# A change to a kernel

A Trainium2 kernel in raw Bass. Each change is traced through the code before it is run; then its result is given, and at the end why.

## The inputs

From the reference program:

~~~python
D_MODEL = 1024
BATCH = 1
SEQ = 256
DEPTH = 2
NSA_HEADS = 8
NSA_GROUPS = 2
NSA_HPG = NSA_HEADS // NSA_GROUPS
NSA_DK = 64
NSA_DV = 64
CMP_BLOCK = 32
CMP_STRIDE = 16
SLC_BLOCK = 64
N_SELECT = 16
WINDOW = 512
MLA_HEADS = 8
MLA_NOPE = 64
MLA_ROPE = 32
MLA_V = 64
MLA_Q_RANK = 384
MLA_KV_RANK = 256
ROPE_THETA = 10000.0
D_FF = 2816
N_MOD = 9
Q_BLOCK = 128
NORM_EPS = 1e-6
IN_SPLITS = (
    NSA_HEADS * NSA_DK,
    NSA_GROUPS * NSA_DK,
    NSA_GROUPS * NSA_DV,
    NSA_GROUPS * NSA_DK,
    NSA_GROUPS * NSA_DV,
    NSA_GROUPS * NSA_DK,
    NSA_GROUPS * NSA_DV,
    3 * NSA_HEADS,
    MLA_Q_RANK,
    MLA_KV_RANK,
    MLA_ROPE,
    2 * D_MODEL,
)
IN_TOTAL = sum(IN_SPLITS)
N_MIXERS = 2
N_A_LAYERS = (DEPTH + 1) // 2
N_B_LAYERS = DEPTH // 2
RMS_EPS = 1e-6
LRU_WIDTH = D_MODEL
LRU_HEADS = 4
LRU_BLOCK = LRU_WIDTH // LRU_HEADS
CONV_WIDTH = 4
LRU_C = 8.0
RWKV_HEAD = 64
RWKV_HEADS = D_MODEL // RWKV_HEAD
DECAY_LORA = 64
AAA_LORA = 64
GATE_LORA = 128
def setup_inputs(seed=0):
    out = dict(first_inputs(seed))
    for name, value in second_inputs(seed + 1).items():
        if name != "x":
            out[name + "_2"] = value
    return out
def setup_inputs(seed=0):
    import zlib
    import numpy as np
    out = dict(_drawn_inputs(seed))
    spreads = {}
    factors = {'cmpk_pe': 3.374,
     'mla_q_norm': 8.0,
     'mla_kv_norm': 5.332,
     'a_conv_b_2': 2.81,
     'a_gate_b_2': 8.0,
     'b_w1_2': 8.0,
     'b_w2_2': 8.0,
     'b_a0_2': 2.907,
     'b_a1_2': 2.999,
     'b_a2_2': 3.08,
     'b_gn_b_2': 33.685,
     'a_b_in_2': 3.126,
     'b_gn_g_2': 2.667}
    for name, (base, spread) in spreads.items():
        noise = np.random.default_rng([zlib.crc32(name.encode()), seed]).standard_normal(out[name].shape)
        drawn = base * np.exp(spread * noise) if base else spread * noise
        out[name] = __import__('jax').numpy.asarray(drawn.astype(out[name].dtype))
    for name, factor in factors.items():
        out[name] = (out[name] * factor).astype(out[name].dtype)
    return out
~~~

## The kernel

This version passes the check below. Parts that the changes do not touch are left out, as marked.

~~~python
import numpy as np
import concourse.bass as bass
from concourse import mybir
from contextlib import ExitStack
F32 = mybir.dt.float32
F32R = mybir.dt.float32r
ALU = mybir.AluOpType
ACT = mybir.ActivationFunctionType
AX = mybir.AxisListType
P = 128
D = 1024
S = 256
KD = D // P
QT = S // P
DEPTH = 2
# ... lines 16 to 19 left out
GROUPS = 2
HPG = HEADS // GROUPS
# ... lines 22 to 26 left out
QH = NOPE + ROPE
# ... lines 28 to 45 left out
HEAP = 112 * 256
TILES = 8
CW = TILES * P
# ... lines 49 to 65 left out
    turn = np.zeros((P, S))
# ... lines 67 to 110 left out
class Halves:
# ... lines 112 to 114 left out
        return self.both[:, i]
# ... lines 116 to 122 stand in the diff
          "kk_a": "kk", "key_copied": "key_tok", "key_swapped": "key_tok", "exp_before": "exp_plus", "inv_t_copied": "y_inv"}
# ... lines 124 to 127 left out
def t_bank(n, q):
# ... lines 129 to 134 stand in the diff
    def __init__(self, nc, ctx, seen):
# ... lines 136 to 143 left out
    def did(self, name, key, also=(), by=1):
        kind = "bank_filled" if name.endswith("_raw") else SHARED.get(name, name)
        self.counts[kind] = self.counts.get(kind, 0) + by
        for event in ((name, key), *also):
            assert event not in self.events, event
            self.events[event] = (kind, self.counts[kind], self.taken)
        return self.sem(kind), by
    def of(self, name, key):
        if self.seen is None:
            return self.sem("first_writing"), 1
        sem, count, taken = self.seen[(name, key)]
        if (name, key) in self.events:
            taken = self.events[(name, key)][2]
        if not self.fixed:
            self.taken = max(self.taken, taken)
        return self.sem(sem), count
def program(nc, dram, out, seen, stream):
    ctx = ExitStack()
    with ctx:
        led = Ledger(nc, ctx, seen)
        did, of = led.did, led.of
        order = []
        kinds, split_no = [], {}
        def ahead(taken):
            free, taken = taken % 1 > 0, int(taken)
# ... lines 169 to 190 left out
        consts = sb("consts", [P, CONST_W])
# ... lines 192 to 197 stand in the diff
        nmax = sb("nmax", [P, 4, HPG])
# ... lines 199 to 205 left out
        heap = sb("heap", [P, HEAP])
        free = [0]
        def take(n):
            free[0] += n
            assert free[0] <= HEAP, free
            return heap[:, free[0] - n:free[0]]
# ... lines 212 to 226 left out
        latent_cols = take((KQ + KKV) * S)
        latent_n = latent_cols.rearrange("p (k t) -> p k t", t=S)
        cmp_prob_t = latent_cols[:, 0:GROUPS * HPG * P].rearrange("p (g j k q) -> p g j k q", g=GROUPS, j=HPG, k=1)
# ... lines 230 to 235 stand in the diff
        key_tok = take(QT * 2 * ROPE).rearrange("p (t c) -> p t c", t=QT)
        kcc = take(CMP_STRIDE)
# ... lines 238 to 243 stand in the diff
        gu = scores[:, :, :, :].rearrange("p a (b m) t -> p (a b) m t", m=2)
# ... lines 245 to 252 left out
        free[0] = 0
        slot = [tall() for _ in range(HEAP // (KD * S))]
        def slots(a, n, off=0):
            return heap[:, a * KD * S + off:a * KD * S + off + n]
        mem_n = slot[0]
        t_out, t_sq = slot[11], slot[12]
        UW = S + CONV - 1
        y_br = slot[1]
        u_pad = slots(2, KD * UW).rearrange("p (k t) -> p k t", t=UW)
        conv, rg, ig, decay, th, lru_b, lru_h = slot[4:11]
        conv_hl = halves("conv", 9 * KD * S)
# ... lines 264 to 270 stand in the diff
        up2 = slots(9, KD * S).rearrange("p (a m t) -> p a m t", m=2, t=S)
        def by_head(i, n=1):
            return slots(i, n * KD * S).rearrange("p (q h m t) -> p q h m t", q=QT, h=RH, m=n)
# ... lines 274 to 299 left out
        SUM_A, SUM_B, SUM_C, PART, SUM_X, ROOT, RSTD, RSTD_X, RX2, RX4 = range(10)
# ... lines 301 to 325 left out
        def vec(name, i=0, n=1):
            a = VEC_AT[name][0]
            return vecs[:, a + i:a + i + n]
# ... lines 329 to 335 left out
        def cols(b, w=S, at=0):
            return bank[:, b, at:at + w]
        ident, ones, eps = const("ident"), const("ones"), const("eps")
        UNITS, PV = [], []
# ... lines 340 to 368 left out
        ADA_FIRST = [seg * KD + k for k in range(KD) for seg in (1, 0)]
        slot_of = {}
        held = {}
        block = ctx.enter_context(nc.Block())
# ... lines 373 to 380 stand in the diff
                sp.dma_start(ring[:, n % RING, 0:w], dram[name][i][:, 0:w]).then_inc(
                    led.sem(f"weights_in_{n % RING}"), 16)
            for j in range(KD // 2):
                sp.wait_ge(*of("x_added", ((DEPTH - 1, 5), 2 * j + 1)))
                sp.dma_start(out[:, 2 * j:2 * j + 2, :], X[:, 2 * j:2 * j + 2, :]).then_inc(
                    *did("out_stored", j, by=16))
            sp.wait_ge(*of("out_stored", KD // 2 - 1))
        @block.tensor
        def _(pe):
            led.taken, led.fixed = 0, True
            readers = {}
            def refill(*banks):
                for b in banks:
                    for event in readers.pop(b, ()):
                        pe.wait_ge(*of(*event))
# ... lines 396 to 415 left out
            def arrived(name, i, w=CW):
                n = take_chunk(name, i, w, "whole")
                pe.wait_ge(led.sem(f"weights_in_{n % RING}"), 16 * (n // RING + 1))
                return ring[:, n % RING, 0:w], ("weights_used", n)
            def mm(o, w, r, first, last):
                return nc.tensor.matmul(o, w, r, start=first, stop=last)
            def hold(b, n):
                refill(b)
                for _ in range(n):
                    mm(cols(b, P), ident, ident, True, True)
            turn = [0]
            def next_bank(n=4):
                turn[0] += 1
                b = (turn[0] - 1) % n
                refill(b)
                return b
            def ada_take(chunks):
                for i in chunks:
                    slot_of[i] = take_chunk("w_ada", i, CW, "ada")
# ... lines 435 to 439 left out
            def squares_sum(n, k, kn, tts=range(QT)):
                if k == 0:
                    refill(4, 5)
                pe.wait_ge(*of("squares", (n, k)))
                src = sq if isinstance(n, int) else t_sq
                for t in tts:
                    mn = mm(bank[:, 4 + t, 0:1], src[:, k, t * P:(t + 1) * P], ones[:, 0:1],
                            k == 0, k == kn - 1)
# ... lines 448 to 472 stand in the diff
                        f = (KD - 1) * part
                        if n in JOINED:
                            hold(7, 2)
                        if part:
                            pe.wait_ge(*of(SUM_DONE[what], (n, f)))
                        else:
                            pe.wait_ge(*of("sum_added", (n, what, KD - 2)))
# ... lines 480 to 482 left out
                mn.then_inc(*did("square_sums", n))
                readers[4] = readers[5] = [("mix_sums", n)]
            def spread_two(n, n2):
                for m, which, b in ((n, RSTD, 6), (n2, RSTD_X, 7)):
# ... lines 487 to 492 stand in the diff
                        pe.wait_ge(*of("rroot", m))
                        for t in range(QT):
                            mn = mm(cols(b, P, t * P), mix_stat[:, which, t:t + 1].broadcast_to((P, P)), ident,
                                    True, True)
                        all_used()
                        mn.then_inc(*did("rstd", m))
                        readers[b] = [("rstd_read", m)]
# ... lines 500 to 505 stand in the diff
                w, *used = cut(name, i)
                b = next_bank() if b is None else b
                for k in range(KD):
                    mn = mm3(cols(b), w, k, [part[:, k, :] for part in x], k == 0, k == KD - 1)
                mn.then_inc(*did(*done, also=used))
                readers[b] = readers_of
                held[done] = b
            def project_wide(name, i, x, done, readers_of, b):
# ... lines 514 to 517 left out
                mn.then_inc(*did(*done, also=used))
                readers[b] = readers_of
            def project_wide_first(items, x, ready, after=()):
# ... lines 521 to 526 stand in the diff
                    for w, *used, done, readers_of, b in took:
                        mn = mm_wide(b, w, k, x, k, k == 0, k == KD - 1)
                        if k == KD - 1:
                            mn.then_inc(*did(*done, also=used))
# ... lines 531 to 546 left out
            def down(name, i0, x, kt, hidden, s, norm, reader="residual", ffn=None):
# ... lines 548 to 550 left out
                for f in range(KD):
                    ada_step(ffn, KF + f)
                    b = next_bank()
                    for k in range(kt):
# ... lines 555 to 569 left out
                        elif ends:
                            mn.then_inc(*did("chunk_used", (s, m), also=ends))
                    readers[b] = [(reader, (s, f))]
                    held["down_raw", (s, f)] = b
                if isinstance(norm, int) and norm < 6:
                    squares_of_two(norm)
                else:
                    if norm == (1, 1):
# ... lines 578 to 591 stand in the diff
# ... lines 592 to 601 left out
            def mix(l, s, norm, next_norm):
# ... lines 603 to 841 left out
                for c in range(4):
                    for name, x, first in (("w_a", oa_hl, 0), ("w_b", ob_hl, 2)):
# ... lines 844 to 848 left out
                        for e in range(2):
# ... lines 850 to 854 left out
                            mn.then_inc(*did(name + "_raw", (l, f), also=used if e else []))
# ... lines 856 to 876 stand in the diff
                            f = 2 * h + e
                            if f % 4 == 0:
                                w, *used = cut("a_gate_w", (g * KD + f) // 4)
# ... lines 880 to 896 left out
            def mem_key(i, f, b, k0, k1):
# ... lines 898 to 900 left out
                w, used = key_chunk[0]
                for k in range(k0, k1):
                    if (i, f) == (0, 0):
                        pe.wait_ge(*of("normed2", ("mem", k)))
                    mn = mm(cols(b), w[:, k * P:(k + 1) * P], mem_n[:, k, :], k == 0, k == KD - 1)
                if k1 == KD:
# ... lines 907 to 928 stand in the diff
# ... lines 929 to 931 left out
                for q in range(QT):
                    refill(4 + 2 * q, 5 + 2 * q)
                    for h in range(MH):
                        for k in range(2):
                            pe.wait_ge(*of("mem_q", (i, 2 * h + k)))
                            mn = mm(bank[:, 4 + 2 * q + h // 2, (h % 2) * S:(h % 2 + 1) * S],
                                    q2[:, 2 * h + k, q * P:(q + 1) * P], k2[:, 2 * h + k, :],
# ... lines 939 to 945 stand in the diff
                    for h in range(MH):
                        for k in range(QT):
                            c = (h % 2) * S + k * P
                            mn = nc.tensor.transpose(bank[:, 4 + 2 * q + h // 2, c:c + P],
                                                     sc2[:, q, h, k * P:(k + 1) * P], ident)
# ... lines 951 to 958 stand in the diff
                    pe.wait_ge(*of("mem_prob_t_b", (i, q)))
# ... lines 960 to 966 stand in the diff
                hold(7, 9)
# ... lines 968 to 1277 left out
        def _(dve):
# ... lines 1279 to 1281 left out
            def work_ahead(upto):
                led.fixed = True
                for n in range(worked[0], upto):
                    worked[0] = n + 1
                    if kinds[n] == "cut":
                        j = split_no[n]
                        dve.wait_ge(*of("weight_upper", j))
                        V.tensor_tensor(w_lo[:, n % RING, :], ring[:, n % RING, :],
                                        w_hi[:, j % SPLITS, :].bitcast(F32), ALU.subtract).then_inc(
                            *did("weight_lower", j))
# ... lines 1292 to 1298 stand in the diff
                        w = ring[:, n % RING, :]
                        V.tensor_tensor_reduce(w, w, c_rows[:, :], half, vec("b_ada", i), ALU.mult, ALU.add,
                                               mod[:, i:i + 1]).then_inc(
                            *did("ada_mod", i, also=[("weights_used", n)]))
                led.fixed = False
            def due(name, key):
                event = of(name, key)
                if not starting[0]:
                    work_ahead(ahead(int(led.taken)))
                return event
            def modulated(*chunks):
                for i in chunks:
                    work_ahead(slot_of[i] + 1)
                    dve.wait_ge(*of("ada_mod", i))
# ... lines 1313 to 1323 left out
            def rstd(n, w=QT):
                dve.wait_ge(*due("root", n))
                V.reciprocal(root[:, 2, 0:w], root[:, 1, 0:w]).then_inc(*did("rroot", n))
# ... lines 1327 to 1484 left out
            def step(ins, also=()):
                link[0] += 1
                ins.then_inc(*did("dve_chain", link[0], also=also))
                dve.wait_ge(*due("dve_chain", link[0]))
# ... lines 1489 to 1495 stand in the diff
            V.tensor_scalar(lam[:, 0, :], lam[:, 0, :], 0.0, None, ALU.max)
            V.tensor_tensor(lam[:, 3, :], vec("final_norm", 0, KD), vec("ln", 0, KD), ALU.mult).then_inc(
# ... lines 1498 to 1516 left out
                    V.scalar_tensor_tensor(mem_n[:, k, :], mem_n[:, k, :], vec("mem_norm", k), cols(4), ALU.mult,
                                           ALU.mult).then_inc(
                        *did("normed2", ("mem", k), also=[("rstd_read", "mem")] if k == KD - 1 else []))
# ... lines 1520 to 1617 left out
            def recurrent(i):
# ... lines 1619 to 1628 left out
                for k in range(KD):
# ... lines 1630 to 1635 left out
                    for tap in range(1, CONV):
                        step(V.scalar_tensor_tensor(conv[:, k, :], u_pad[:, k, tap:tap + S],
                                                    vec("conv_w", tap * KD + k), conv[:, k, :],
                                                    ALU.mult, ALU.add),
# ... lines 1640 to 1647 stand in the diff
                    V.tensor_tensor(ig[:, k, :], ig[:, k, :], conv[:, k, :], ALU.mult).then_inc(
                        *did("i_conv", k))
                for k in range(KD):
                    dve.wait_ge(*due("lru_tanh", k))
# ... lines 1652 to 1821 left out
                    V.tensor_tensor(of_heads(lak, n), ps[:, 1, 0], mask("before"), ALU.mult).then_inc(
                        *did("mats_part", (n, 0)))
# ... lines 1824 to 1916 left out
        def _(act):
# ... lines 1918 to 1920 left out
            def work_ahead(upto):
                led.fixed = True
                for n in range(worked[0], upto):
                    worked[0] = n + 1
                    if kinds[n] == "cut":
                        j = split_no[n]
                        act.wait_ge(led.sem(f"weights_in_{n % RING}"), 16 * (n // RING + 1))
                        if j >= SPLITS:
                            act.wait_ge(*of("cut_used", j - SPLITS))
                        A.activation(w_hi[:, j % SPLITS, :], ring[:, n % RING, :], ACT.Copy).then_inc(
                            *did("weight_upper", j))
                led.fixed = False
            def due(name, key):
                event = of(name, key)
                if not starting[0]:
                    work_ahead(ahead(led.taken))
                return event
# ... lines 1938 to 1945 left out
            def squares(n, ready):
# ... lines 1947 to 1952 left out
            def root_of(n, counts=(D,)):
                act.wait_ge(*due("square_sums", n))
                for c, cnt in enumerate(counts):
                    A.activation(root[:, 1, 2 * c:2 * c + 2], bank[:, 4:6, c], ACT.Sqrt, scale=1.0 / cnt, bias=eps
                                 ).then_inc(*did("root_part", (n, c), also=[("root", n)] * (c == len(counts) - 1)))
            def mix_root(n, what, ready):
# ... lines 1959 to 1966 stand in the diff
                    A.activation(xn[:, k, :], xn[:, k, :], ACT.Identity, bias=sh(k)).then_inc(
# ... lines 1968 to 1974 stand in the diff
                            act.wait_ge(*due("hidden_lower", (s, f - 4)))
                        b = pair_bank(2 * f)
                        A.activation(gu[:, f % 4], bank[:, b:b + 2, S:2 * S], ACT.Copy).then_inc(
                            *did("gate_up_half", (s, f)))
                    if s == 0 and f == 8:
                        act.dma_start(attn_consts, dram["attn_consts"]).then_inc(
                            *did("attn_consts_in", 0, by=16))
                        act.dma_start(w2[:, :, :], dram["w2"]).then_inc(*did("w2_in", 0, by=16))
# ... lines 1983 to 1986 left out
                    if f >= 2:
# ... lines 1988 to 1993 stand in the diff
                    A.activation(wk[:, i, :], cols(held["in_raw", (l, i)]), ACT.Square).then_inc(*did("squares", (("m", l), i)))
                for i in range(2, 4):
                    act.wait_ge(*due("in_raw", (l, 5 + i)))
                    A.activation(kv_t[:, i, :], cols(held["in_raw", (l, 5 + i)]), ACT.Copy).then_inc(*did("kv_attn", (l, i)))
                root_of(("m", l), (QRANK, KVRANK))
                for i in range(HPG):
                    act.wait_ge(*due("in_raw", (l, 9 + i)))
                    A.activation(q_t[:, i, :], cols(held["in_raw", (l, 9 + i)]), ACT.Copy, scale=DK ** -0.5).then_inc(
# ... lines 2002 to 2055 left out
                def out_t(i):
                    q, us = PV[i]
# ... lines 2058 to 2092 left out
                for part in range(1, len(GATE_PARTS)):
# ... lines 2094 to 2110 stand in the diff
                    shift(n, lambda k: mods(l, 3 * s3, k))
# ... lines 2112 to 2140 left out
            def recurrent(i):
                for f in LRU_ORDER:
                    if f >= KD:
                        evac("lru_in_raw", f, u_pad[:, f - KD, CONV - 1:], "lru_in", ACT.Identity,
                             bias=vec("b_in", f))
                        k = f - KD - 1
                        if k >= 0:
                            upper(conv_hl, k, conv[:, k, :], ("conv", k), ("conv_upper", k))
# ... lines 2149 to 2155 stand in the diff
                             bias=vec("gate_b", g * KD + f))
                act.wait_ge(*due("lam", 0))
                act.wait_ge(*due("lru_gate", (0, KD - 1)))
                for k in range(KD):
                    A.activation(decay[:, k, :], rg[:, k, :], ACT.Exp, scale=lam[:, 3, k:k + 1]).then_inc(
                        *did("lru_decay", k))
                    A.activation(th[:, k, :], rg[:, k, :], ACT.Tanh, scale=lam[:, 2, k:k + 1]).then_inc(
                        *did("lru_tanh", k))
                keys(i, range(2))
                for k in range(KD):
                    act.wait_ge(*due("lru_mult_sq", k))
                    A.activation(lru_b[:, k, :], lru_b[:, k, :], ACT.Sqrt).then_inc(*did("lru_mult", k))
# ... lines 2168 to 2172 left out
                mixed((i, 0), (i, 1), ln(i, 1), lambda f: vec("b_out", f))
            def keys(i, fs=range(KD)):
# ... lines 2175 to 2180 stand in the diff
                act.wait_ge(*due("rstd_x", (i, 2)))
                for q in range(QT):
                    act.wait_ge(*due("mem_neg_max", (i, q)))
                    for h in range(MH):
                        A.activation(sc2[:, q, h, :],
# ... lines 2186 to 2196 stand in the diff
                                 bank[:, 4 + 2 * q, :].rearrange("p (j k q) -> p j k q", j=2, k=2),
                                 ACT.Copy).then_inc(*did("mem_prob_t_a", (i, q)))
                for q in range(QT):
                    act.wait_ge(*due("mem_out_raw", (i, q)))
                    A.activation(o2_hl[0][:, :, q * P:(q + 1) * P],
                                 bank[:, 2 * q:2 * q + 2, :].rearrange("p b (f q) -> p (b f) q", f=4),
                                 ACT.Copy).then_inc(*did("mem_out_upper", (i, q)))
# ... lines 2204 to 2220 left out
            def delta_mixer(i):
                act.dma_start(delta_consts[:, :], dram["delta_consts"]).then_inc(
                    *did("delta_consts_in", 0, by=16))
                def part(j, k):
                    A.activation(xs_t[j][:, k, :], xn[:, k, :], ACT.Identity,
                                 scale=vecs[:, mu_rest + {3: 1, 4: 4, 5: 5}[j] * KD + k:][:, 0:1]).then_inc(
# ... lines 2227 to 2291 left out
            def delta_core():
# ... lines 2293 to 2311 left out
                for q in range(QT):
                    act.wait_ge(*due("pu_raw", q))
                    A.activation(head_units(q, 0), solved_banks(q, 0), ACT.Copy).then_inc(*did("pu_front", q))
                for cs, bs in (((0, 1), (0, 1)), ((2, 3), (6, 7))):
                    act.wait_ge(*due("own_raw", cs))
                    for c, b in zip(cs, bs):
                        A.activation(xn[:, :, c * CH:(c + 1) * CH],
# ... lines 2319 to 2325 stand in the diff
                due("rstd", n)
            def entered_upper(n, n2, gain):
                for k in range(KD):
# ... lines 2329 to 2331 left out
                    A.activation(xn_hl[0][:, k, :], X[:, k, :], ACT.Identity, scale=gain(k)).then_inc(
                        *did("normed_upper", (n2, k)))
                due("rstd", n)
# ... lines 2335 to 2343 stand in the diff
                else:
# ... lines 2345 to 2354 left out
        def _(pool):
# ... lines 2356 to 2363 left out
            def sums(n):
                for f in range(1, KD - 1):
                    for what in sums_of(n):
                        pool.wait_ge(*of(SUM_DONE[what], (n, f)))
                        if f > 1:
                            pool.wait_ge(*of("sum_added", (n, what, f - 1)))
                        acc = sum_tile(n, what, 0)
                        G.tensor_tensor(acc, acc, sum_tile(n, what, f), ALU.add).then_inc(
                            *did("sum_added", (n, what, f)))
            def added(n):
                for k in range(n[1] != 5, KD):
# ... lines 2375 to 2380 stand in the diff
                if l == 0:
                    pool.wait_ge(*of("attn_consts_in", 0))
                pool.wait_ge(*of("rope_key", l))
                G.tensor_tensor(rope_k[rr, :], rope_k[rr, :], const("turn")[rr, :], ALU.mult).then_inc(
# ... lines 2385 to 2390 left out
                    G.tensor_tensor(x, x, bcast_mid(const("turn")[rr, :], 2), ALU.mult).then_inc(
                        *did("turned", (l, p2)))
# ... lines 2393 to 2398 left out
                    G.tensor_tensor(s_, s_, bcast(den[:, u % 4, :], w), ALU.mult).then_inc(*did("probs", (l, u)))
# ... lines 2400 to 2406 stand in the diff
                        pool.wait_ge(*of("normed2", ((i, 0), k)))
                        G.tensor_tensor(xx[:, k, 1:S], xn[:, k, 0:S - 1], xn[:, k, 1:S], ALU.subtract).then_inc(
                            *did("xx_rest", k))
                    for k in range(KD):
                        pool.wait_ge(*of("rkv", (1, k)))
                        G.tensor_tensor(kk_t[:, k, :], k_t[:, k, :], vec("k_k", k).broadcast_to((P, S)), ALU.mult).then_inc(
# ... lines 2413 to 2453 left out
def tiles(w):
    k, f = w.shape
    t = w.reshape(k // P, P, f // P, P).transpose(2, 0, 1, 3)
    return np.ascontiguousarray(t.reshape(-1, TILES, P, P).transpose(0, 2, 1, 3)).reshape(-1, P, CW)
def columns(v):
    return v.reshape(-1, P).T
def laid_out(x):
    a = {k: np.asarray(v) for k, v in x.items()}
    L = range(DEPTH)
# ... lines 2463 to 2481 left out
    each = lambda f: np.concatenate([f(l) for l in L])
# ... lines 2483 to 2515 left out
    d["lora2"] = np.stack([np.pad(v, ((0, P - v.shape[0]), (0, 0))) for v in lora])
# ... lines 2517 to 2524 stand in the diff
    for target in (*scrap, nc):
        dram = {k: target.dram_tensor(k + "_dram", s, F32, kind="ExternalInput").ap()
# ... lines 2527 to 2539 left out
~~~

## The check

Each version is built for the chip and then run in the instruction-level simulator with its race detector on. The run must end, and the outputs must be finite and agree with the reference within bounds. A version can fail by a data race, a semaphore race, a deadlock, NaN or inf, wrong values, a read of memory that it has not written, or a refusal by the build. The simulator fills memory that was never written with NaN and refuses most reads of bytes that still belong to an earlier tile.

## Change 1, to the kernel above

~~~diff
--- before.py
+++ after.py
@@ -116,7 +116,8 @@
     def __iter__(self):
         return iter((self.both[:, 0], self.both[:, 1]))
 FILLED = ("square_sums", "rstd", "head_sums", "head_spread", "chunk_used")
-SHARED = {"root_part": "root", **{n: "bank_filled" for n in FILLED},
+SHARED = {"root_part": "root", "mem_root": "root", "mem_gained": "lru_tanh", "mem_rstd": "rden",
+          "mem_kept": "x_in", "mem_back": "x_in", "mem_v_in": "mem_in", **{n: "bank_filled" for n in FILLED},
           **{n: "half_copied" for n in ("gate_up_half", "up2_half", "mixed_half")},
           **{n: "halves_added" for n in ("gate_up", "up2", "mixed")},
           "xs_part": "xs_upper", "mu_rest": "gain_product", "k_gain": "lora_out", "k_mixed": "kk",
@@ -129,6 +130,11 @@
     return turn_of(n) ^ (4 if q else 2)
 def i_bank(n, q):
     return turn_of(n) ^ (4 * (n == LEVELS - 1) + 2 * q)
+VALUE_BANKS = [0, 1, 2, 3, 6, 7, 3, 6]
+EARLY_VALUES = [(0, f) for f in range(KD - 1)] + [(1, f) for f in range(KD - 1)]
+AT_START = len(VALUE_BANKS)
+def value_at(n):
+    return EARLY_VALUES[AT_START + n - 1]
 def inv_t_done(n, q):
     return ("inv_t" if q else "inv_t_copied"), (n, q)
 class Ledger:
@@ -192,6 +198,8 @@
         vecs = sb("vecs", [P, VEC_W])
         mod = sb("mod", [P, DEPTH * NMOD * KD])
         c_rows = sb("c_rows", [P, D])
+        mem_store = nc.dram_tensor("mem_store", (P, KD, S), F32, kind="Internal").ap()
+        value_store = nc.dram_tensor("value_store", (DEPTH, P, KD, QT, P), F32, kind="Internal").ap()
         silu = sb("silu", [P, 2, S])
         root = sb("root", [P, 4, 4])
         mix_stat = sb("mix_stat", [P, 10, QT])
@@ -230,6 +238,7 @@
         v_mla = tall(QT, HEADS * DK)
         oa_hl = parts("branch_a", free[0], free[0] + HPG * S, n=HPG)
         take(2 * HPG * S)
+        branch_b_at = free[0]
         ob_hl = parts("branch_b", free[0], free[0] + HPG * S, n=HPG)
         take(2 * HPG * S)
         cmp_h = take(2 * CMP_STRIDE).rearrange("p (v n) -> p v n", v=2)
@@ -238,6 +247,8 @@
         vcc = take(P)[0:CMP_STRIDE, :]
         rope_k = take(S)
         attn_consts = take(ATTN_W)
+        mem_g = heap[:, branch_b_at:branch_b_at + KD * S].rearrange("p (k t) -> p k t", t=S)
+        value_stage = take(2 * S).rearrange("p (u c) -> p u c", u=2)
         bank = ctx.enter_context(nc.psum_tensor("banks", [P, 8, 512], F32))
         hid = arena.rearrange("p (k t) -> p k t", t=S)
         hid_hl = halves("hidden", 0, KF)
@@ -264,7 +275,7 @@
         lru_hl = halves("lru", 5 * KD * S)
         q2, k2 = slot[1], slot[13]
         o2_hl = halves("memory_read", 9 * KD * S)
-        v2 = slots(5, KD * S).rearrange("p (k c) -> p k c", k=QT)
+        v2 = slots(5, KD * S).rearrange("p (f t c) -> p f t c", f=KD, t=QT)
         sc2 = slots(2, KD * S).rearrange("p (u h k) -> p u h k", u=QT, h=MH)
         pt2 = slots(3, KD * S).rearrange("p (u h k q) -> p u h k q", u=QT, h=MH, k=QT)
         hid2_hl = halves("hidden2", KD * S, KF2)
@@ -373,8 +384,8 @@
         @block.sync
         def _(sp):
             led.taken = 0
+            sp.dma_start(vecs[:, :], dram["vecs"]).then_inc(*did("vecs_in", 0, by=16))
             sp.dma_start(c_rows[:, :], dram["c_rows"]).then_inc(*did("c_in", 0, by=16))
-            sp.dma_start(vecs[:, :], dram["vecs"]).then_inc(*did("vecs_in", 0, by=16))
             for n, (name, i, w) in enumerate(stream):
                 if n >= RING:
                     sp.wait_ge(*of("weights_used", n - RING))
@@ -448,25 +459,62 @@
                 if k == kn - 1:
                     mn.then_inc(*did("square_sums", n))
                     readers[4] = readers[5] = [("root", n)]
+            value_chunk = [None]
+            def mem_value(l, f, b, a, z, late=False):
+                for m in range(a, z):
+                    t, k = m // KD, m % KD
+                    if m == 0:
+                        refill(b)
+                        value_chunk[0] = arrived("c_w_v", l * KD + f)
+                    if m < KD:
+                        if (l, f) == EARLY_VALUES[0]:
+                            pe.wait_ge(*of("mem_gained", k))
+                        elif (l, f) in (value_at(2), value_at(5)) and m == 0:
+                            pe.wait_ge(*of("mem_back", l if (l, f) == value_at(5) else 0))
+                    w, used = value_chunk[0]
+                    src = mem_n if late else mem_g
+                    mn = mm(cols(b, P, t * P), src[:, k, t * P:(t + 1) * P], w[:, k * P:(k + 1) * P],
+                            k == 0, k == KD - 1)
+                if z == QT * KD:
+                    mn.then_inc(*did("mem_v_raw", (l, f), also=[used]))
+                    readers[b] = [("mem_v", (l, f))]
+                    held["mem_v_raw", (l, f)] = b
+            def early_value(u, a=0, z=QT * KD):
+                n = u + 1 - AT_START
+                mem_value(*EARLY_VALUES[u], VALUE_BANKS[u] if n < 1 else 3 if n == 6 else 7, a, z)
+            def gap_value(n, a, z):
+                early_value(AT_START + n - 1, a, z)
             def squares_of_two(n):
-                hold(7, 0 if n == "mem" else 3)
+                gap_value(n, 0, 4)
                 pe.wait_ge(*of("sum_added", (n, SUM_A, KD - 2)))
                 squares_sum(n, 0, KD)
                 squares_sum(n, KD - 1, KD)
             def all_used():
                 led.taken = len(order) + 0.5
             def spread(n):
-                hold(7, 4)
+                if n:
+                    gap_value(n, 4, 10)
                 refill(4)
                 pe.wait_ge(*of("rroot", n))
                 for t in range(QT):
                     mn = mm(cols(4, P, t * P), root[:, 2, t:t + 1].broadcast_to((P, P)), ident, True, True)
                 mn.then_inc(*did("rstd", n))
                 readers[4] = [("rstd_read", n)]
-                if n != "mem":
-                    hold(7, 8 if n else 60)
+                if n:
+                    gap_value(n, 10, 16)
+                    hold(6, 4)
+            def spread_mem():
+                refill(4)
+                pe.wait_ge(*of("mem_rstd", 0))
+                for t in range(QT):
+                    mn = mm(cols(4, P, t * P), root[:, 3, t:t + 1].broadcast_to((P, P)), ident, True, True)
+                mn.then_inc(*did("rstd", "mem"))
+                readers[4] = [("rstd_read", "mem")]
             def mix_sums(n, wait=0):
-                hold(7, wait)
+                if n == 6:
+                    gap_value(n, 0, 5)
+                else:
+                    hold(7, wait)
                 refill(4, 5)
                 for part in range(2):
                     for what in sums_of(n):
@@ -487,6 +535,8 @@
                     if m is not None:
                         if n == (1, 1):
                             mem_key(1, KD - 2, 7, 4, 7)
+                        elif n == 6:
+                            gap_value(n, *((5, 9) if m == n else (9, 13)))
                         else:
                             hold(7 if m == n else 5, 4)
                         refill(b)
@@ -500,6 +550,10 @@
                 if n == (1, 1):
                     mem_key(1, KD - 2, 7, 7, KD)
                     mem_keys(1, [KD - 1])
+                elif n == 6:
+                    gap_value(n, 13, 16)
+                    spread_mem()
+                    hold(5, 4)
                 else:
                     hold(5, 12 if n2 == (1, 0) else 10)
             def project(name, i, x, done, readers_of, b=None):
@@ -521,6 +575,7 @@
                 for *_, b in items:
                     refill(b)
                 took = [(*cut(name, i), done, readers_of, b) for name, i, done, readers_of, b in items]
+                held.setdefault("first_cuts", len(order))
                 ada_take(after)
                 for k in range(KD):
                     pe.wait_ge(*of(ready[0], (ready[1], k)))
@@ -578,14 +633,15 @@
                         mem_key(1, KD - 2, 7, 0, 4)
                     mix_sums(norm, 0 if norm == (1, 1) else 6)
             def ffn(s, l, which, norm, next_norm):
-                spread(norm)
+                if s:
+                    spread(norm)
                 def items(f):
                     return [(which + "_gate", l * KF + f, ("gate_raw", (s, f)), [("gate_up", (s, f))],
                              pair_bank(2 * f)),
                             (which + "_up", l * KF + f, ("up_raw", (s, f)), [("gate_up", (s, f))],
                              pair_bank(2 * f + 1))]
                 project_wide_first(items(0) + items(1)[0:1], xn_hl, ("normed_lower", norm),
-                                   ADA_FIRST[KD + 4:] if s == 0 else ())
+                                   ADA_FIRST[KD + 3:] if s == 0 else ())
                 if s == 0:
                     hold(7, 8)
                 else:
@@ -856,21 +912,43 @@
                             readers[b] = [(name + "_gated", (l, f))]
                             held[name + "_raw", (l, f)] = b
                 down("w_out", l * KD, xn_hl, KD, "merged_lower", s, next_norm)
+            early_value(0)
+            ada_take(ADA_FIRST[0:2])
+            early_value(1)
+            ada_take(ADA_FIRST[2:4])
             pe.wait_ge(*of("consts_in", 0))
             for k in range(KD):
                 squares_sum(0, k, KD)
-            ada_take(ADA_FIRST[:KD + 4])
+            early_value(2)
+            ada_take(ADA_FIRST[4:6])
+            spread(0)
+            early_value(3)
+            ada_take(ADA_FIRST[6:7])
+            refill(5)
+            pe.wait_ge(*of("sum_added", ("mem", SUM_A, KD - 2)))
+            pe.wait_ge(*of("squares", ("mem", KD - 1)))
+            for t in range(QT):
+                for k in (0, KD - 1):
+                    mn = mm(bank[:, 5, t:t + 1], t_sq[:, k, t * P:(t + 1) * P], ones[:, 0:1], k == 0, k == KD - 1)
+            mn.then_inc(*did("square_sums", "mem"))
+            readers[5] = [("root", "mem")]
+            early_value(4)
+            ada_take(ADA_FIRST[7:9])
+            early_value(5)
+            ada_take(ADA_FIRST[9:10])
+            early_value(6)
+            ada_take(ADA_FIRST[10:11])
+            early_value(7)
             for l in range(DEPTH):
                 ffn(3 * l, l, "ffn1", 3 * l, 3 * l + 1)
                 mix(l, 3 * l + 1, 3 * l + 1, 3 * l + 2)
                 ffn(3 * l + 2, l, "ffn2", 3 * l + 2, 3 * l + 3)
             spread_two(6, (0, 0))
             def recurrent(i):
+                turn[0] = 0
                 project_all([("a_w_in", f, ("lru_in_raw", f), [("lru_in", f)])
                              for f in LRU_ORDER],
                             xn_hl, ("normed_lower", (i, 0)))
-                squares_of_two("mem")
-                spread("mem")
                 for g in range(2):
                     for h in range(LRU_HEADS):
                         for e in range(2):
@@ -907,22 +985,6 @@
                     mn.then_inc(*did("mem_k_raw", (i, f), also=[used]))
                     readers[b] = [("mem_k", (i, f))]
                     held["mem_k_raw", (i, f)] = b
-            def mem_values(i):
-                for e in range(2):
-                    bs = [2 * e, 2 * e + 1]
-                    refill(*bs)
-                    for k in range(KD):
-                        if k % 2 == 0:
-                            w, used = arrived("c_w_v", (i * 2 + e) * KD // 2 + k // 2)
-                        for t in range(QT):
-                            mn = mm(cols(bs[t], 512), mem_n[:, k, t * P:(t + 1) * P],
-                                    w[:, k % 2 * 512:(k % 2 + 1) * 512], k == 0, k == KD - 1)
-                        if k == KD - 1:
-                            mn.then_inc(*did("mem_v_raw", (i, e), also=[used]))
-                        elif k % 2:
-                            mn.then_inc(*did("chunk_used", (i, "v", e, k), also=[used]))
-                    readers[bs[0]] = readers[bs[1]] = [("mem_v", (i, e))]
-                    held["mem_v_raw", (i, e)] = bs[0]
             def cross(i):
                 project_all([("c_w_q", i * KD + f, ("mem_q_raw", (i, f)), [("mem_q", (i, f))])
                              for f in range(KD)], xn_hl, ("normed_lower", (i, 2)))
@@ -939,7 +1001,7 @@
                                     k == 0, k == 1)
                     mn.then_inc(*did("mem_scores_raw", (i, q)))
                     readers[4 + 2 * q] = readers[5 + 2 * q] = [("mem_exps", (i, q))]
-                mem_values(i)
+                mem_value(i, KD - 1, next_bank(), 0, QT * KD, late=True)
                 for q in range(QT):
                     refill(4 + 2 * q, 5 + 2 * q)
                     pe.wait_ge(*of("mem_probs", (i, q)))
@@ -951,8 +1013,8 @@
                     mn.then_inc(*did("mem_prob_t_raw", (i, q)))
                     readers[4 + 2 * q] = [("mem_prob_t_a", (i, q))]
                     readers[5 + 2 * q] = [("mem_prob_t_b", (i, q))]
-                for e in range(2):
-                    pe.wait_ge(*of("mem_v", (i, e)))
+                pe.wait_ge(*of("mem_v", (i, KD - 1)))
+                pe.wait_ge(*of("mem_v_in", i))
                 for q in range(QT):
                     refill(2 * q, 2 * q + 1)
                     pe.wait_ge(*of("mem_prob_t_a", (i, q)))
@@ -960,7 +1022,7 @@
                     for f in range(KD):
                         for k in range(QT):
                             mn = mm(bank[:, 2 * q + f // 4, (f % 4) * P:(f % 4 + 1) * P],
-                                    v2[:, k, f * P:(f + 1) * P], pt2[:, q, f // 2, k, :],
+                                    v2[:, f, k, :], pt2[:, q, f // 2, k, :],
                                     k == 0, k == QT - 1)
                     mn.then_inc(*did("mem_out_raw", (i, q)))
                     readers[2 * q] = readers[2 * q + 1] = [("mem_out_lower", (i, q))]
@@ -1292,7 +1354,7 @@
                     elif kinds[n] == "ada":
                         i = order[n][1]
                         half = 0.5 if i // KD % NMOD in (2, 8) else 1.0
-                        if n == 0:
+                        if i == ADA_FIRST[0]:
                             dve.wait_ge(*of("c_act", 0))
                             dve.wait_ge(*of("bias_half", 0))
                         dve.wait_ge(led.sem(f"weights_in_{n % RING}"), 16 * (n // RING + 1))
@@ -1489,7 +1551,9 @@
             bias_steps()
             modulated(KD, 0, KD + 1, 1, KD + 2, 2)
             rstd(0)
-            modulated(KD + 3, 3)
+            modulated(KD + 3)
+            dve.wait_ge(*due("root", "mem"))
+            V.reciprocal(root[:, 3, 0:QT], root[:, 0, 0:QT]).then_inc(*did("mem_rstd", 0))
             lv = vec("lam", 0, KD)
             step(V.tensor_scalar(lam[:, 0, :], lv, -1.0, None, ALU.mult))
             step(V.tensor_tensor(lam[:, 1, :], lv, lam[:, 0, :], ALU.max), [("lam_abs", 0)])
@@ -1640,8 +1704,8 @@
                              [("conv", k)] if tap == CONV - 1 else [])
                     for done in [k - 1] * (k > 0) + [k] * (k == KD - 1):
                         lower(conv_hl, done, conv[:, done, :], ("conv_upper", done), ("conv_lower", done))
-                rstd("mem")
                 dve.wait_ge(*due("rstd", "mem"))
+                dve.wait_ge(*due("mem_in", 1))
                 mem_normed()
                 for k in range(KD):
                     dve.wait_ge(*due("lru_gate", (1, k)))
@@ -1959,8 +2023,36 @@
                 act.wait_ge(*due(ready, n))
                 A.activation(stat_of(ROOT), stat_of(what), ACT.Sqrt, scale=1.0 / D, bias=eps).then_inc(
                     *did("root_part", (n, 0), also=[("root", n)]))
+            def value_out(u):
+                l, f = EARLY_VALUES[u]
+                if u == 0:
+                    act.wait_ge(*due("mem_rstd", 0))
+                act.wait_ge(*due("mem_v_raw", (l, f)))
+                if u >= 2:
+                    act.wait_ge(*due(f"value_stored_{u % 2}", u - 2))
+                b = held["mem_v_raw", (l, f)]
+                for t in range(QT):
+                    ins = A.activation(value_stage[:, u % 2, t * P:(t + 1) * P], cols(b, P, t * P), ACT.Identity,
+                                       scale=root[:, 3, t:t + 1])
+                ins.then_inc(*did("mem_v", (l, f)))
+                act.wait_ge(*due("mem_v", (l, f)))
+                act.dma_start(value_store[l][:, f], value_stage[:, u % 2, :].rearrange("p (t c) -> p t c", t=QT)
+                              ).then_inc(*did(f"value_stored_{u % 2}", u, by=16))
+            def values_in(i):
+                us = [u for u, (l, f) in enumerate(EARLY_VALUES) if l == i]
+                for u in us[-2:]:
+                    act.wait_ge(*due(f"value_stored_{u % 2}", u))
+                act.dma_start(v2[:, 0:KD - 1], value_store[i][:, 0:KD - 1]).then_inc(*did("mem_v_in", i, by=16))
             def shift(n, sh):
                 for k in range(KD):
+                    if n == 0 and k in (1, 4):
+                        value_out({1: 2, 4: 3}[k])
+                    if n == 0 and k == 5:
+                        value_out(4)
+                        work_ahead(held["first_cuts"])
+                        value_out(5)
+                    if n == 0 and k == 7:
+                        value_out(6)
                     if k == KD - 2:
                         starting[0] = False
                     act.wait_ge(*due("scaled", (n, k)))
@@ -1968,7 +2060,11 @@
                         *did("normed", (n, k)))
                     upper(xn_hl, k, xn[:, k, :], ("normed", (n, k)), ("normed_upper", (n, k)))
             def ffn(s):
+                value_out(AT_START + s - 1)
                 for f in range(KF + 2):
+                    if s == 0 and f == 4:
+                        act.wait_ge(*due("mem_gained", KD - 1))
+                        act.dma_start(mem_store, mem_g).then_inc(*did("mem_kept", 0, by=16))
                     if f < KF:
                         act.wait_ge(*due("up_raw", (s, f)))
                         if f >= 4:
@@ -1988,6 +2084,9 @@
                         upper(hid_hl, f - 2, gu[:, (f - 2) % 4, 0, :], ("hidden", (s, f - 2)),
                               ("hidden_upper", (s, f - 2)))
             def mix(l, s):
+                value_out(AT_START + s - 1)
+                if l == 0:
+                    act.wait_ge(*due("mem_kept", 0))
                 for i in range(KQ + KKV):
                     act.wait_ge(*due("in_raw", (l, i)))
                     A.activation(latent[:, i, :], cols(held["in_raw", (l, i)]), ACT.Copy).then_inc(*did("latent", (l, i)))
@@ -2094,17 +2193,32 @@
                     merge_gate(part)
                 for f in range(KD):
                     upper(xn_hl, f, xn[:, f, :], ("merged", (s, f)), ("merged_upper", (s, f)))
+                act.dma_start(mem_g, mem_store).then_inc(*did("mem_back", l, by=16))
+            act.dma_start(mem_n, dram["mem"]).then_inc(*did("mem_in", 0, by=16))
             act.dma_start(X[:, :, :], dram["x"]).then_inc(*did("x_in", 0, by=16))
             act.dma_start(consts[:, :], dram["consts"]).then_inc(*did("consts_in", 0, by=16))
+            act.wait_ge(*due("vecs_in", 0))
+            act.wait_ge(*due("mem_in", 0))
+            for k in range(KD):
+                A.activation(mem_g[:, k, :], mem_n[:, k, :], ACT.Identity, scale=vec("mem_norm", k)).then_inc(
+                    *did("mem_gained", k))
             act.wait_ge(*due("c_in", 0))
             A.activation(c_rows[:, :], c_rows[:, :], ACT.Silu).then_inc(*did("c_act", 0))
+            for k in range(KD):
+                A.activation(t_sq[:, k, :], mem_n[:, k, :], ACT.Square).then_inc(*did("squares", ("mem", k)))
             act.wait_ge(*due("x_in", 0))
             squares(0, None)
+            act.wait_ge(*due("consts_in", 0))
             root_of(0)
+            act.wait_ge(*due("square_sums", "mem"))
+            A.activation(root[:, 0, 0:QT], bank[:, 5, 0:QT], ACT.Sqrt, scale=1.0 / D, bias=eps).then_inc(
+                *did("mem_root", 0, also=[("root", "mem")]))
             act.wait_ge(*due("lam_abs", 0))
             A.activation(lam[:, 2, :], lam[:, 1, :], ACT.Exp, scale=-1.0).then_inc(*did("lam_exp", 0))
             act.wait_ge(*due("lam_exp", 0))
             A.activation(lam[:, 2, :], lam[:, 2, :], ACT.Ln, bias=1.0).then_inc(*did("lam_ln", 0))
+            value_out(0)
+            value_out(1)
             for l in range(DEPTH):
                 for s3 in range(3):
                     n = 3 * l + s3
@@ -2149,7 +2263,6 @@
                     else:
                         evac("lru_in_raw", f, y_br[:, f, :], "lru_in", ACT.Gelu_apprx_tanh, bias=vec("b_in", f))
                 upper(conv_hl, KD - 1, conv[:, KD - 1, :], ("conv", KD - 1), ("conv_upper", KD - 1))
-                root_of("mem")
                 for g, dst in ((0, rg), (1, ig)):
                     for f in range(KD):
                         evac("lru_gate_raw", (g, f), dst[:, f, :], "lru_gate", ACT.Sigmoid,
@@ -2175,6 +2288,7 @@
                 for f in fs:
                     evac("mem_k_raw", (i, f), k2[:, f, :], "mem_k")
             def cross(i):
+                values_in(i)
                 for f in range(KD):
                     evac("mem_q_raw", (i, f), q2[:, f, :], "mem_q", scale=256 ** -0.5)
                 mix_root((i, 2), SUM_X, "mix_sums")
@@ -2186,11 +2300,9 @@
                                      bank[:, 4 + 2 * q + h // 2, (h % 2) * S:(h % 2 + 1) * S], ACT.Exp,
                                      scale=mix_stat[:, RSTD_X, q:q + 1], bias=nmax[:, q, h:h + 1], accum_out=den[:, q, h:h + 1]).then_inc(
                             *did("mem_exp", (i, q, h), also=[("mem_exps", (i, q))] if h == MH - 1 else []))
-                for e in range(2):
-                    act.wait_ge(*due("mem_v_raw", (i, e)))
-                    b = held["mem_v_raw", (i, e)]
-                    A.activation(v2[:, :, e * 512:(e + 1) * 512], bank[:, b:b + 2, :], ACT.Copy).then_inc(
-                        *did("mem_v", (i, e)))
+                act.wait_ge(*due("mem_v_raw", (i, KD - 1)))
+                A.activation(v2[:, KD - 1].rearrange("p t c -> p (t c)"), cols(held["mem_v_raw", (i, KD - 1)]),
+                             ACT.Copy).then_inc(*did("mem_v", (i, KD - 1)))
                 for q in range(QT):
                     act.wait_ge(*due("mem_prob_t_raw", (i, q)))
                     A.activation(pt2[:, q, 0:2, :, :],
@@ -2319,7 +2431,7 @@
                                      bank[:, b, :].rearrange("p (k t) -> p k t", t=CH), ACT.Copy).then_inc(
                             *did("own", c))
             two_roots(6, (0, 0))
-            act.dma_start(mem_n, dram["mem"]).then_inc(*did("mem_in", 0, by=16))
+            act.dma_start(mem_n, dram["mem"]).then_inc(*did("mem_in", 1, by=16))
             def normed_upper(n):
                 for k in range(KD):
                     upper(xn_hl, k, xn[:, k, :], ("normed2", (n, k)), ("normed_upper", (n, k)))
@@ -2335,9 +2447,7 @@
                 for k in range(KD):
                     A.activation(t_sq[:, k, :], X[:, k, :], ACT.Square).then_inc(*did("squares", (n2, k)))
             normed_upper((0, 0))
-            act.wait_ge(*due("mem_in", 0))
-            for k in range(KD):
-                A.activation(t_sq[:, k, :], mem_n[:, k, :], ACT.Square).then_inc(*did("squares", ("mem", k)))
+            value_out(AT_START + 5)
             for i in range(DEPTH):
                 if i == 0:
                     recurrent(i)
@@ -2375,6 +2485,7 @@
                     pool.wait_ge(*of("mixed_n", (n, k)))
                     G.tensor_tensor(X[:, k, :], X[:, k, :], t_out[:, k, :], ALU.add).then_inc(
                         *did("x_added", (n, k)))
+            sums("mem")
             for l in range(DEPTH):
                 ffn(3 * l)
                 sums(3 * l + 1)
@@ -2400,7 +2511,6 @@
                 sums(3 * l + 2)
                 ffn(3 * l + 2)
                 sums(3 * l + 3)
-            sums("mem")
             for i in range(DEPTH):
                 if i == 1:
                     for k in range(KD):
@@ -2517,8 +2627,7 @@
     for n in ("c_w_q", "c_w_o", "m_w_up", "m_w_down"):
         d[n] = each(lambda l: tiles(a[n + "_2"][l]))
     d["c_w_kv"] = each(lambda l: tiles(a["c_w_kv_2"][l][:, 0:D]))
-    d["c_w_v"] = a["c_w_kv_2"][:, :, D:].reshape(DEPTH, KD // 2, 2, P, 2, 512).transpose(
-        0, 4, 1, 3, 2, 5).reshape(-1, P, CW)
+    d["c_w_v"] = each(lambda l: tiles(a["c_w_kv_2"][l][:, D:]))
     return {k: np.ascontiguousarray(v) for k, v in d.items()}
 def build(scrap, nc, shapes):
     seen, stream = None, []
~~~

### Trace

1. Hunks, in order.
- SHARED puts mem_root on "root", mem_gained on "lru_tanh", mem_rstd on "rden", mem_kept and mem_back on "x_in", mem_v_in on "mem_in".
- VALUE_BANKS and EARLY_VALUES: 14 value tiles, u = 0..13; AT_START = 8.
- New DRAM mem_store and value_store; `mem_g` over branch_b; `value_stage` of 512 floats from the heap.
- v2 is viewed as (f t c). SP loads vecs first.
- PE: mem_value, early_value and gap_value replace most holds; spread_mem; mem sums move to the start in bank 5; mem_values goes.
- DVE: the ada guard changes; `root[:, 3]` gets mem's reciprocal; a wait on mem_in 1 is added.
- ACT: value_out, values_in, mem_kept, mem_back, and mem squares at the start.
- Pool: sums("mem") moves first. Host: c_w_v uses tiles.

2. Weight layout. `tiles` gives chunk l*8+f as [P, 8, P], so `w[:, k*P:(k+1)*P]` is rows kP, columns fP. The product with `src[:, k, t*P:...]` as stationary operand puts tokens on partitions and 128 value columns at t*P in one bank: 256 floats of 512. `v2[:, f, k, :]` then reads token block k, column block f. This agrees with the old product.

3. Scaling. Does `scale=root[:, 3, t:t+1]` pair with the right token? The mem sums use t_sq as stationary operand and ones as moving, so column t of bank 5 holds tokens tP..tP+127 on partitions. Sqrt goes to `root[:, 0]`, the reciprocal to `root[:, 3]`, and `mem_rstd` is waited in value_out(0). Later value_out calls follow on the same engine. The final (l, 7) tile uses normalised mem_n with Copy. The arithmetic holds.

4. Bank accumulation. In bank 5 the groups for t = 0 and t = 1 run one after the other. The Trainium skill's PSUM page says first_mm clears bits and not data, so column 0 survives. Gap values split into ranges of m keep their two groups, t = 0 and then t = 1, on bank 7 (bank 3 for n = 6), and the n < 6 holds on bank 7 are removed where a gap stands. For n = 6 the remaining hold uses bank 5, not 3.

5. Startup deadlock. early_value(6) takes bank 3 again and waits for mem_v of u = 3, which ACT issues at shift k = 4 before `scaled (0,4)`. That needs scaled 0..3, hence ADA_FIRST[0:8], already taken (10 entries by then). early_value(7) takes bank 6 again and needs u = 4, at k = 5, after scaled (0,4), whose chunks are entries 8 and 9: taken. ACT then does work_ahead to first_cuts, set by PE after its three cuts; the chunks ahead of them are drained by PE and by DVE's ada work. The remaining entries `ADA_FIRST[KD + 3:]` start at 11, after [10:11]. No cycle shows.

6. Tile counting. ACT calls value_out 0, 1; then 2, 3, 4, 5, 6 in shift(0); 7 in ffn(0); 8 in mix(1); 9, 10 in ffn(2), ffn(3); 11 in mix(4); 12 in ffn(5); 13 after normed_upper((0,0)). PE emits 0..7 and gaps n = 1..6, that is u = 8..13. They match.

7. Shared DMA counts. x_in reaches 16, mem_kept 32, mem_back 48 and 64. ACT waits x_in, then mem_kept before mix(0). mem_back 0 is waited by PE at value 9, and value_out(9) waits that raw result before mem_back 1 is issued. mem_in reaches 16, 32, 48, 64: the second is waited by DVE before mem_normed, which PE's keys need, and ACT evacuates keys before cross. Each count has a single order.

8. mem_g against branch_b. branch_b is 2*4*256 = 2048 floats, exactly KD*S. Gap 1 reads end before mix(0) proceeds, through value_out(8); mem_kept is waited there too. mem_back follows all merged values, so PE has read branch_b. Whether mem_g overlaps slot 12 (t_sq) depends on takes in left-out lines; it is not judged.

9. value_out's staging. The stage half is u % 2, and reuse waits `value_stored_{u % 2}` for u-2. Since the names value_stored_0 and _1 are new, all their waits stand in the diff: this one, and values_in, which waits `us[-2:]`. For i = 0 those are u = 5 and 6; for i = 1 they are 12 and 13.

10. So who waits for the store of u = 13 before its stage bytes change owner? value_stage comes from `take`, inside the heap of 28672 floats. After `free[0] = 0`, the slots carve the same heap into 28672/2048 = 14 pieces, with no remainder. Every stage address is therefore inside some slot of the second half.

11. Following u = 13: ACT issues `act.dma_start(value_store[l][:, f], value_stage[:, 1, :]...)` just before `recurrent(0)`. Its completion count is not waited until values_in(1), at cross(1). Meanwhile recurrent(0) writes y_br (slot 1), u_pad (2 and 3), conv to lru_h (4 to 10), and t_out (11) and t_sq (12) through the mixing step; keys(0) writes k2 (13). As the last take, the stage most likely sits high, in slot 13, where ACT's `evac("mem_k_raw", (i, f), k2[:, f, :], "mem_k")` lands.

12. Could ACT's program order close it? ACT only issues the transfer. The Trainium skill's DMA page says the completion semaphore is the ordering a kernel author has. mem_in 1 is issued before this store and is not its completion. mem_v_in 0 comes after recurrent(0). No printed wait covers the read of the stage. The store of u = 12, issued in ffn(5), is in the same state: only values_in(1) waits for it.

13. DRAM side: value_store is written by the stores and read after both last stores, with earlier ones chained by the u-2 waits. v2's DMA into slot 5 follows the mixer's evacuated outputs, so PE has finished with lru_hl. These close.

14. Weighing: arithmetic, banks, counts and startup close. The stage bytes of u = 12 and 13 are still being read by DMAs whose completion nothing awaits when the second half rewrites the heap, a write after read unordered on every schedule. In time the stores would normally be long finished, so values would likely be right, and only an ordering check would object. The forecast is a data race on value_stage against the slot buffer over it.

Verdict before the run: it fails with a data race (chance of passing: 30 in 100).

### Result

The version failed with a data race.

~~~text
RaceCondition: Single-core race (core 0)
WRITE(heap) without proper synchronization with prior op READ(heap) that updates value_stored_1 to 112, but this WRITE only waited on value_stored_1 >= 96. The prior op is SDMA packets on HWDGE queue of Activation (qActDynamicHW) engines 0,1,2,3,4,5,6,7,8,9,10,11,12,13,14,15 (#22 on engine 0).
Prior Instruction I-24620 : ACT DMACopy wait:S[mem_v]>=14 out=[dt.float32@value_store_set+263680:[[2048, 128], [1, 256]]] in=[dt.float32@heap_set+28112:[[28672, 128], [1, 256]]] queue=qActDynamicHW mode=Copy oob_is_err=True cce_op=AluOpType.bypass single_packet=False ant_dge_precooked=True  update:S[value_stored_1]+=16
Current Instruction I-24811 : ACT Activation wait:S[bank_filled]>=575 out=[dt.float32@heap_set+27904:[[28672, 128], [1, 256]]] in=[dt.float32@banks_set+512:[[4096, 128], [1, 256]], 0, 1, 0] func=ActivationFunctionType.Copy  update:S[mem_k]++1
~~~

## Trying a fix

Steps 11 and 12 found it. Offset 28112 is `value_stage` half 1, and 112 is the seventh odd store, u = 13; 96 is u = 11. The write at 27904 is `k2` tile 5 in slot 13. A wait for u = 13 is needed before `recurrent(0)`.

~~~diff
--- before.py
+++ after.py
@@ -2449,4 +2449,5 @@
             normed_upper((0, 0))
             value_out(AT_START + 5)
+            act.wait_ge(*due("value_stored_1", AT_START + 5))
             for i in range(DEPTH):
                 if i == 0:
~~~

ACT now waits for count 112 before any `mem_k` write, so the stage read of u = 13 has ended. The store of u = 12 precedes `mem_in` 1 in the same rings, whose completion reaches the keys through DVE, and u = 13 also follows it. The transfer needs nothing further, so no deadlock should arise, and no count or space changes. The risk is a second fault in the later `v2` load or the late value tile. Chance of passing: 73 in 100.

The patched version passed the check.

The run confirms that the wait for u = 13 closes the fault; the patched version was not run on a chip. It cures it and keeps the whole change. It gives up the overlap of the last store with the start of `recurrent(0)`. The cause's "needed before `recurrent(0)`" is too strong: just before `keys(i, range(2))`, ahead of the first write to `k2`, would also do. The patched version's run did not test u = 12 alone.

## Why change 1 failed

The rule comes from the Trainium skill's DMA page: the completion semaphore is the ordering that a kernel author has. ACT's program order only issues the store. Before the change there was neither a stage nor a store, so the slot needed no such wait.

The hazard is therefore real on a chip too: a late read would store key bytes as values. A long mixer lies between, so damage is improbable; not run.

The trace in hindsight. Steps 9 to 11 decided it. Step 11's "most likely sits high, in slot 13" was a guess over left-out takes, and the message confirms it.

Step 12 is wrong on u = 12: "is in the same state: only values_in(1) waits for it". That store is issued in ffn(5), before the mem_in 1 transfer on the same ACT queue, and DVE awaits that transfer before `mem_normed()`, hence before the keys. Within one ring a later packet's write comes after an earlier packet's read, and both transfers span 128 partitions, so the read for u = 12 was ordered. Step 14 repeats the slip with "u = 12 and 13". The pass of the patched version does not test this: the store of u = 13 comes later in the same rings, so the added wait also covers the read for u = 12.

The printed lines do not give the place of `mem_g`, so step 8's doubt about slot 12 cannot be settled by reading. The patched version passed with right values, so no harmful overlap showed.

To carry over. When a change stages data in a heap that is later carved up again, find a wait that covers each last DMA reading the stage, on its own semaphore or on that of a later transfer that runs through all the same rings, and check that it is ordered before the first write by the new owner of those bytes.
